# A change to a kernel

A Trainium2 kernel in raw Bass. Each change is traced through the code before it is run; then its result is given, and at the end why.

## The inputs

From the reference program:

~~~python
D_MODEL = 1024
BATCH = 1
SEQ = 256
DEPTH = 2
D_CONV = 256
CONV_WIDTH = 3
D_SSM = 256
SSM_GROUP = 16
N_SSM_GROUPS = D_SSM // SSM_GROUP
SSM_STATE = 64
DT_MIN = 1e-3
DT_MAX = 1e-1
N_Q_HEADS = 8
N_KV_HEADS = 2
HEAD_DIM = 64
D_ATTN = N_Q_HEADS * HEAD_DIM
D_KV = N_KV_HEADS * HEAD_DIM
WINDOW = 128
BLOCK = 128
N_BRANCH = 3
D_FF = 2816
ALPHA = (2 * DEPTH) ** 0.25
BETA = (8 * DEPTH) ** -0.25
LN_EPS = 1e-5
D_IN = 3 * D_CONV + D_SSM + D_ATTN + 2 * D_KV + N_BRANCH * D_MODEL
kernel_name = 'hybrid_gated_conv_s5_swa_macaron_deepnorm'
~~~

The reference program's inputs, by name, type and shape:

~~~text
x: float32 [1, 256, 1024]
ffn1_w_gate: float32 [2, 1024, 2816]
ffn1_w_up: float32 [2, 1024, 2816]
ffn1_w_down: float32 [2, 2816, 1024]
ln1_g: float32 [2, 1024]
ln1_b: float32 [2, 1024]
w_in: float32 [2, 1024, 4864]
conv_w: float32 [2, 3, 256]
conv_b: float32 [2, 256]
ssm_a_re: float32 [2, 16, 64]
ssm_a_im: float32 [2, 16, 64]
ssm_log_dt: float32 [2, 16]
ssm_b_re: float32 [2, 16, 64, 16]
ssm_b_im: float32 [2, 16, 64, 16]
ssm_c_re: float32 [2, 16, 16, 64]
ssm_c_im: float32 [2, 16, 16, 64]
ssm_d: float32 [2, 256]
ssm_w_glu: float32 [2, 256, 256]
attn_sinks: float32 [2, 8]
w_br_conv: float32 [2, 256, 1024]
w_br_ssm: float32 [2, 256, 1024]
w_br_attn: float32 [2, 512, 1024]
w_out: float32 [2, 1024, 1024]
ln2_g: float32 [2, 1024]
ln2_b: float32 [2, 1024]
ffn2_w_gate: float32 [2, 1024, 2816]
ffn2_w_up: float32 [2, 1024, 2816]
ffn2_w_down: float32 [2, 2816, 1024]
ln3_g: float32 [2, 1024]
ln3_b: float32 [2, 1024]
~~~

## The kernel

This version passes the check below. Parts that the changes do not touch are left out, as marked.

~~~python
import math
from contextlib import ExitStack
import concourse.bass as bass
from concourse import mybir
F32 = mybir.dt.float32
F32R = mybir.dt.float32r
BF16 = mybir.dt.bfloat16
ALU = mybir.AluOpType
ACT = mybir.ActivationFunctionType
AX = mybir.AxisListType
P = 128
DEPTH, D, SEQ, DFF = 2, 1024, 256, 2816
KC = D // P
# ... lines 14 to 19 stand in the diff
FFN_CHUNKS = 3 * STEPS
PROJ_CHUNKS = 19
MIX_CHUNKS = PROJ_CHUNKS + 8
LAYER_CHUNKS = 2 * FFN_CHUNKS + MIX_CHUNKS
MIX0 = FFN_CHUNKS
FFN0 = (0, FFN_CHUNKS + MIX_CHUNKS)
KV, QA, QB, UU, CC, HH, BB, GATE0 = range(8)
BRANCH = (19, 20, 21, 23)
OUT = (22, 24, 25, 26)
BRANCH_BANKS = ((0, 1, 2), (4, 5, 6), (7, 4, 5), (4, 5, 6))
OFF_B, OFF_C, OFF_H, OFF_U, OFF_Q, OFF_K, OFF_G = 0, 256, 512, 768, 1024, 1536, 1792
HD, HEADS = 64, 8
# ... lines 32 to 43 left out
LANDED = [16 * sum(DMAS[_j] for _j in range(_k % SLOTS, _k + 1, SLOTS)) for _k in range(LAYER_CHUNKS)]
LANDED_LAYER = [16 * sum(DMAS[_s::SLOTS]) for _s in range(SLOTS)]
# ... lines 46 to 48 left out
class Events:
    def __init__(self, sem, layer, before=0, unit=1):
        self.sem, self.layer, self.before, self.unit = sem, layer, before, unit
    def at(self, l, n):
        return l * (self.layer * self.unit) + (n + self.before) * self.unit
class Chain:
    def __init__(self, layer):
        self.layer, self.n, self.base = layer, 0, 0
    def enter(self, l):
        self.before = self.n
        self.base = l * self.layer
    def leave(self):
        assert self.n - self.before == self.layer, (self.n - self.before, self.layer)
# ... lines 62 to 64 left out
def trunk(nc, x, ffn1_w_gate, ffn1_w_up, ffn1_w_down, ln1_g, ln1_b, w_in, conv_w, conv_b,
# ... lines 66 to 69 left out
    with ctx:
        def sb(name, shape, dt=F32):
            return ctx.enter_context(nc.sbuf_tensor(name, shape, dt))
        def overlay(first, second):
# ... lines 74 to 78 left out
            return over + kept if held is second else kept + over
        raw = [sb(f"raw{s}", [P, CHUNK]) for s in range(SLOTS)]
        w_hi = [sb(f"w_hi{s}", [P, CHUNK], F32R) for s in range(SLOTS)]
        w_lo = [sb(f"w_lo{s}", [P, CHUNK], F32R) for s in range(SLOTS)]
        xT = sb("xT", [P, KC, 2, SEQ], F32R)
        ax = sb("ax", [P, NT, D])
        gates, res, xTf, gb = overlay(
            [("gates", [P, 3, KC, SEQ], F32)],
            [("res", [P, NT, D], F32), ("xTf", [P, KC, SEQ], F32), ("gb", [P, 2, D], F32)])
        probsT, rows_hi, rows_lo = overlay(
            [("probsT", [P, 2 * HEADS, P], F32)],
            [("rows_hi", [P, 2, 2, SEQ], F32R), ("rows_lo", [P, 2, 2, SEQ], F32R)])
        S1, y_attn = overlay([("S1", [P, HEADS, 2 * P], F32)], [("y_attn", [P, 4, 2, SEQ], F32R)])
        S0, b_in, b_blk, c_in = overlay(
            [("S0", [P, HEADS, P], F32)],
            [("b_in", [P, 2, STATE_TILES, 16], F32), ("b_blk", [P, 2, STATE_TILES, 32], F32),
             ("c_in", [P, 2, 2, 2, HD], F32)])
        bTz, y_cs = overlay([("bTz", [P, STATE_TILES, 2, P], F32)], [("y_cs", [P, 4, 2, SEQ], F32R)])
        td, act, hid = overlay([("td", [P, 2, 2, SEQ], F32)], [("act", [P, 2, SEQ], F32), ("hid", [P, 2, SEQ], F32)])
        qT, cv_c, cv_h = overlay([("qT", [P, 4, SEQ], F32)], [("cv_c", [P, 2, SEQ], F32), ("cv_h", [P, 2, SEQ], F32)])
        kz = sb("kz", [P, 2, SEQ])
        vz = sb("vz", [P, 2, 2, P])
        mask = sb("mask", [P, 2 * P])
        sinks = sb("sinks", [P, HEADS])
        mx = sb("mx", [P, 2, HEADS])
        negm = sb("negm", [P, 2, HEADS])
        esink = sb("esink", [P, 2, HEADS])
        psum_p = sb("psum_p", [P, 2, HEADS])
        rden = sb("rden", [P, 2, HEADS])
        rot_c = sb("rot_c", [P, STATE_TILES, SEQ])
        rot_s = sb("rot_s", [P, STATE_TILES, SEQ])
# ... lines 110 to 115 stand in the diff
        cv_z = sb("cv_z", [P, 2, SEQ + 2])
        ln_rows = td[:, 0].rearrange("p a t -> p (a t)")[0:N_LN, 0:P]
        small_rows = td[:, 1].rearrange("p a t -> p (a t)")[0:N_SMALL, 0:P]
        dt_rows = td[:, 1].rearrange("p a t -> p (a t)")[ROW_DT:ROW_DT + 16, P:P + 2]
        lnT = sb("lnT", [P, 6, DEPTH, KC])
        smallT = sb("smallT", [P, N_SMALL])
        sc, bnst, mv, veps, rstd = overlay(
            [("sc", [P, 7, STATE_TILES], F32)],
            [("bnst", [P, NT, 2, 6], F32), ("mv", [P, NT, 2], F32), ("veps", [P, NT], F32), ("rstd", [P, NT], F32)])
        ln_cur = sb("ln_cur", [P, 6, KC])
        in_cur = sb("in_cur", [P, 3, STATE_TILES])
# ... lines 127 to 130 left out
        ident = sb("ident", [P, P])
# ... lines 132 to 134 left out
        ps = ctx.enter_context(nc.psum_tensor("ps", [P, 8, 512], F32))
        acc = ps[:, 0:4, :].rearrange("p (t h) n -> p t h n", t=NT)
        def sem(name):
            return ctx.enter_context(nc.semaphore(name))
        x_landed, small_landed, out_stored = sem("x_landed"), sem("small_landed"), sem("out_stored")
        landed = [sem(f"landed{s}") for s in range(SLOTS)]
# ... lines 141 to 145 left out
        rows_made, pro_tp, pro_small = (
            sem("rows_made"), sem("pro_tp"), sem("pro_small"))
        hi_made = Events(sem("hi_made"), LAYER_CHUNKS)
        lo_made = Events(sem("lo_made"), LAYER_CHUNKS, before=SLOTS)
        used = Events(sem("used"), LAYER_CHUNKS, before=SLOTS)
        silu_made = Events(sem("silu_made"), 2 * STEPS)
        h_made = Events(sem("h_made"), 2 * STEPS)
        h_hi = Events(sem("h_hi"), 2 * STEPS)
        h_lo = Events(sem("h_lo"), 2 * STEPS)
        res_made = Events(sem("res_made"), 3 * NT)
        var_made = Events(sem("var_made"), 3 * NT)
# ... lines 157 to 166 stand in the diff
        in_made = Events(sem("in_made"), 1)
        state_act = Events(sem("state_act"), 4)
        state_dve = Events(sem("state_dve"), 2)
        coef_made = Events(sem("coef_made"), 2)
        cur_made = Events(sem("cur_made"), 1)
        bblk_made = Events(sem("bblk_made"), 1)
# ... lines 173 to 178 stand in the diff
        negm_made = Events(sem("negm_made"), 1)
        exp_made = Events(sem("exp_made"), 1)
        rden_made = Events(sem("rden_made"), 1)
        probs_made = Events(sem("probs_made"), 2)
        pT_done = Events(sem("pT_done"), 6)
        pT_made = Events(sem("pT_made"), 6)
        pv_done = Events(sem("pv_done"), 2)
        ya_hi = Events(sem("ya_hi"), 2)
        ya_lo = Events(sem("ya_lo"), 2)
        bu_done = Events(sem("bu_done"), 4)
        bu_made = Events(sem("bu_made"), 4)
# ... lines 190 to 211 left out
        def cols(slot):
            return slot[:, :].rearrange("p (c n) -> p c n", c=KC)
        def wide(slot):
            return slot[:, :].rearrange("p (c n) -> p c n", c=2)
        block = ctx.enter_context(nc.Block())
        @block.sync
        def _(sp):
            sp.dma_start(res[:, :, :], x[0].rearrange("(t p) d -> p t d", p=P)).then_inc(x_landed, 16)
            sp.sem_inc(lo_made.sem, SLOTS)
            sp.sem_inc(used.sem, SLOTS)
            def load(l, k, parts, slot=None):
                slot = k % SLOTS if slot is None else slot
                sp.wait_ge(lo_made.sem, lo_made.at(l, k - SLOTS + 1))
                sp.sem_inc(carried, 1)
                for dst, src in parts(raw[slot]):
                    sp.dma_start(dst, src).then_inc(landed[slot], 16)
# ... lines 228 to 233 left out
            def load_norm(l, g, b):
                for n, v in enumerate((g, b)):
# ... lines 236 to 251 left out
            def q_columns(l, a):
                def parts(r):
                    src = at_layer(w_in, l).rearrange("(c p) n -> p c n", p=P)
                    for m in range(2):
                        for hf in range(2):
                            c0, to = OFF_Q + (4 * hf + 2 * a + m) * HD, (2 * m + hf) * HD
                            yield cols(r)[:, :, to:to + HD], src[:, :, c0:c0 + HD]
                return parts
            def branch_columns(l, j):
                def parts(r):
                    n = slice(256 * j, 256 * j + 256)
                    yield cols(r)[:, 0:2, :], at_layer(w_br_conv, l).rearrange("(c p) n -> p c n", p=P)[:, :, n]
                    yield cols(r)[:, 2:4, :], at_layer(w_br_ssm, l).rearrange("(c p) n -> p c n", p=P)[:, :, n]
                    for hf in range(2):
                        src = at_layer(w_br_attn, l)[hf * 256:hf * 256 + 256]
                        yield cols(r)[hf * HD:hf * HD + HD, 4:8, :], src.rearrange("(m p) n -> p m n", p=HD)[:, :, n]
                return parts
            with sp.Fori(0, DEPTH) as l:
                def params_and_norm1():
                    sp.wait_ge(ax_made.sem, ax_made.at(l, 0))
                    small = layer_landed.sem
                    for n, v in enumerate((ssm_b_re, ssm_b_im)):
                        sp.dma_start(b_in[:, n], v[bass.ds(l, 1)].rearrange(
                            "a (t g) s c -> (a g s) t c", g=2)).then_inc(small, 16)
                    for n, v in enumerate((ssm_c_re, ssm_c_im)):
# ... lines 277 to 284 left out
                for k, c0 in ((KV, OFF_K), (QA, None), (QB, None), (UU, OFF_U), (CC, OFF_C), (HH, OFF_H), (BB, OFF_B)):
                    load(l, MIX0 + k, q_columns(l, k - QA) if c0 is None else columns(w_in, l, c0))
# ... lines 287 to 299 left out
                    load_norm(l, ln2_g, ln2_b)
                def norm3():
                    sp.wait_ge(ax_made.sem, ax_made.at(l, 2 * NT))
                    load_norm(l, ln3_g, ln3_b)
                load_ffn(l, 1, ffn2_w_gate, ffn2_w_up, ffn2_w_down, norm2, nothing, norm3)
            for t in range(NT):
                sp.wait_ge(x_made.sem, x_made.at(DEPTH - 1, 2 * NT + t + 1))
                sp.dma_start(out[0, t * P:t * P + P, :], res[:, t, :]).then_inc(out_stored, 16)
            sp.wait_ge(out_stored, 16 * NT)
        @block.tensor
        def _(pe):
# ... lines 311 to 325 stand in the diff
                for t in tiles:
                    for c in range(2):
                        tok = slice(t * P, t * P + P)
                        for left, right, first in ((rows_hi, h, True), (rows_hi, w, False), (rows_lo, h, False)):
                            for n in range(2):
                                last = mm(acc[:, t, n, :], left[:, buf, c, tok], right[:, c, n * 512:n * 512 + 512],
                                          start=start and first and c == 0, stop=stop and left is rows_lo and c == 1,
                                          skip_group_check=True)
                return last
            def both_done(last):
# ... lines 336 to 344 stand in the diff
                for t in range(NT):
                    for h in range(2):
                        mm(acc[:, t, h, :], zero_b[:, 0:P], zero_b[:, :], start=True, stop=False,
                           skip_group_check=True)
# ... lines 349 to 356 stand in the diff
                    take(l, k0 + i * 3 - 1)
                    pe.wait_ge(silu_made.sem, silu_made.at(l, s0 + i))
                    project(2, 4)
                    take(l, k0 + i * 3)
                    pe.wait_ge(h_made.sem, h_made.at(l, s0 + i))
                    project(0, 5)
                    take(l, k0 + i * 3 + 1)
                    pe.wait_ge(h_lo.sem, h_lo.at(l, s0 + i))
                with pe.Fori(1, STEPS - 1) as i:
                    step(i)
# ... lines 367 to 374 left out
            def norm_transposes(l, norm):
                for t in range(NT):
                    pe.wait_ge(xn_made.sem, xn_made.at(l, norm * NT + t + 1))
                    transposes(l, norm, t, res)
# ... lines 379 to 384 left out
            nc.tensor.transpose(ps[:, 0, 0:N_LN], ln_rows, ident[0:N_LN, 0:N_LN])
            nc.tensor.transpose(ps[:, 0, P:P + N_SMALL], small_rows, ident[0:N_SMALL, 0:N_SMALL]).then_inc(pro_tp, 1)
            pe.wait_ge(pro_small, 1)
            for t in range(NT):
                for h in range(2):
                    mm(acc[:, t, h, :], zero_b[:, 0:P], zero_b[:, :], start=True, stop=False, skip_group_check=True)
            with pe.Fori(0, DEPTH) as l:
                ffn(l, 0, 0)
                norm_transposes(l, 0)
                def chunk(k):
                    take(l, MIX0 + k)
                    if k >= 2:
                        pe.wait_ge(proj_read.sem, proj_read.at(l, k - 1))
                    if k != KV:
# ... lines 399 to 416 stand in the diff
                        pe.wait_ge(bu_made.sem, bu_made.at(l, q))
                    for t in range(2 * q, 2 * q + 2):
                        for ri in range(2):
                            last = mm(ps[:, t % 2, ri * SEQ:ri * SEQ + SEQ], bTz[:, t, ri, :], uT[:, t // 4, :],
                                      start=True, stop=True)
                    last.then_inc(bu_done.sem, 1)
                def output_states(q):
                    pe.wait_ge(xre_made.sem, xre_made.at(l, q + 1))
                    pe.wait_ge(xim_made.sem, xim_made.at(l, q + 1))
                    ct = q // 2
                    for t in range(2 * q, 2 * q + 2):
                        for ri in range(2):
                            last = mm(ps[:, 2, ct * SEQ:ct * SEQ + SEQ], cTz[:, t, ri, :], sw[:, ri, t % 2, :],
                                      start=t % 4 == 0 and ri == 0, stop=t % 4 == 3 and ri == 1)
                    last.then_inc(c_done.sem, 1)
                def transpose_probs(S, parts, g0, first):
                    for g in range(parts):
# ... lines 434 to 436 left out
                        for n in range(4):
                            i = 4 * g + n
                            src = S[:, i // 2, (i % 2) * P:(i % 2) * P + P] if parts == 4 else S[:, i, :]
                            last = nc.tensor.transpose(ps[:, b, n * P:n * P + P], src, ident[:, :])
                        last.then_inc(pT_done.sem, 1)
                def attend(blk):
                    pe.wait_ge(pT_made.sem, pT_made.at(l, 4 if blk else 6))
                    for m in range(4):
                        terms = [(j, kb) for j in range(2) for kb in range(blk + 1)]
                        for n, (j, kb) in enumerate(terms):
                            head = m + 4 * j
                            i = 2 * head + kb if blk else head
# ... lines 449 to 457 stand in the diff
                    for ri in range(2):
                        n = (2 * u + ri) * P
# ... lines 460 to 470 stand in the diff
                last.then_inc(scores_done.sem, 1)
                for head in range(HEADS):
                    last = mm(ps[:, 6 + head // 4, (head % 4) * P:(head % 4) * P + P],
                              qT[:, head % 4, 0:P], kz[:, head // 4, 0:P], start=True, stop=True)
                last.then_inc(scores_done.sem, 1)
                chunk(CC)
                chunk(HH)
                pe.wait_ge(s_made.sem, s_made.at(l, 2))
                input_states(0)
                chunk(BB)
                chunk(7)
                input_states(1)
                chunk(8)
                output_states(0)
                chunk(9)
# ... lines 486 to 488 left out
                chunk(10)
                output_states(1)
                attend(1)
                chunk(11)
# ... lines 493 to 495 left out
                chunk(12)
# ... lines 497 to 499 left out
                chunk(13)
                chunk(14)
                output_states(3)
                chunk(15)
                pe.wait_ge(gelu_made.sem, gelu_made.at(l, 1))
                pe.wait_ge(glu_landed.sem, glu_landed.at(l, 1))
                for co in range(2):
                    for c in range(2):
                        last = mm(ps[:, 0, co * SEQ:co * SEQ + SEQ], w_glu[:, c, co * P:co * P + P], sw[:, 0, c, :],
                                  start=c == 0, stop=c == 1)
                last.then_inc(glu_done.sem, 1)
                chunk(16)
                chunk(17)
                chunk(18)
                def branch(j):
                    k = MIX0 + BRANCH[j]
                    take(l, k)
                    h, w = cols(w_hi[k % SLOTS]), cols(w_lo[k % SLOTS])
                    for b, (y, kc, yc) in enumerate(((y_cs, (0, 1), 0), (y_cs, (2, 3), 0), (y_attn, (4, 5, 6, 7), 4))):
# ... lines 519 to 521 left out
                        elif j == 1 and b < 2:
                            pe.wait_ge(proj_read.sem, proj_read.at(l, PROJ_CHUNKS))
                        elif j == 2 and b:
                            pe.wait_ge(br_read.sem, br_read.at(l, 3 + b))
                        elif j == 3:
                            pe.wait_ge(br_read.sem, br_read.at(l, 8 if b == 0 else 9))
                        for m in range(2):
                            o = ps[:, BRANCH_BANKS[j][b], m * SEQ:m * SEQ + SEQ]
                            n = slice(m * P, m * P + P)
                            for c in kc:
                                mm(o, h[:, c, n], y[:, c - yc, 0, :], start=c == kc[0], stop=False)
                                mm(o, h[:, c, n], y[:, c - yc, 1, :], start=False, stop=False)
                                last = mm(o, w[:, c, n], y[:, c - yc, 0, :], start=False, stop=c == kc[-1])
                    last.then_inc(used.sem, 1)
                def output(j, tiles=range(NT)):
# ... lines 537 to 539 left out
                    return accumulate(k % SLOTS, j % 2, start=j == 0, stop=j == 3, tiles=tiles)
# ... lines 541 to 557 left out
        def _(sc_):
            act_ = nc.scalar.activation
            def split(l, k, slot=None, land=None):
                s = k % SLOTS if slot is None else slot
                n = LANDED[k] if land is None else land
                sc_.wait_ge(landed[s], l * LANDED_LAYER[s] + n)
                sc_.wait_ge(used.sem, used.at(l, k - SLOTS + 1))
                nc.scalar.copy(w_hi[s][:, :], raw[s][:, :]).then_inc(hi_made.sem, 1)
            def silu(l, n, k):
                sc_.wait_ge(used.sem, used.at(l, k + 1))
                act_(act[:, :, :], ps[:, 4, :].rearrange("p (m t) -> p m t", m=2), ACT.Silu).then_inc(silu_made.sem, 1)
            def hidden_hi(l, n, k, buf=0):
                sc_.wait_ge(h_made.sem, h_made.at(l, n))
                sc_.wait_ge(used.sem, used.at(l, k + 1))
                nc.scalar.copy(rows_hi[:, buf], hid[:, :, :]).then_inc(h_hi.sem, 1)
            def discretise(l):
                sc_.wait_ge(in_made.sem, in_made.at(l, 1))
                act_(sc[:, 0, :], in_cur[:, 2, :], ACT.Exp).then_inc(state_act.sem, 1)
                sc_.wait_ge(state_dve.sem, state_dve.at(l, 1))
                act_(st_cur[:, 0], sc[:, 1, :], ACT.Exp).then_inc(state_act.sem, 1)
                sc_.wait_ge(state_dve.sem, state_dve.at(l, 2))
                act_(st_cur[:, 2], sc[:, 2, :], ACT.Sin).then_inc(state_act.sem, 1)
                act_(sc[:, 3, :], sc[:, 2, :], ACT.Sin, scale=0.5).then_inc(state_act.sem, 1)
            def ffn(l, f, ahead):
# ... lines 582 to 588 left out
                def step(i, last):
                    hidden_hi(l, s0 + i, k0 + i * 3 - 2)
                    split(l, k0 + i * 3 + 1, 1, LANDED[k0 + 1] + i * 16)
                    silu(l, i + 1, k0 + i * 3 - 1)
                    split(l, k0 + i * 3 + 2, 2, LANDED[k0 + 2] + i * 16)
                    if not last:
                        split(l, k0 + i * 3 + 3, 0, LANDED[k0] + i * 16 + 16)
                step(1, False)
                if not f:
                    discretise(l)
                with sc_.Fori(2, STEPS - 1) as i:
# ... lines 600 to 621 stand in the diff
                dma(small_rows[row:row + 16, :],
                    v.rearrange("l (t g) s -> (l t) (g s)", g=2)).then_inc(small_landed, 16)
            dma(small_rows[ROW_CW:ROW_CW + 12, :],
                conv_w.rearrange("l w (c p) -> (l w c) p", p=P)).then_inc(small_landed, 16)
            for row, v in ((ROW_CB, conv_b), (ROW_D, ssm_d)):
                dma(small_rows[row:row + 4, :], v.rearrange("l (c p) -> (l c) p", p=P)).then_inc(small_landed, 16)
# ... lines 628 to 638 stand in the diff
                split(l, MIX0 + 1)
                norm(l, 0, 0)
                def bank(k):
                    return ps[:, 4 + k % 2, :]
                def read(k, dst):
                    sc_.wait_ge(used.sem, used.at(l, MIX0 + k + 1))
                    nc.scalar.copy(dst, bank(k).rearrange("p (m t) -> p m t", m=2)).then_inc(proj_read.sem, 1)
                def gate(k):
                    sc_.wait_ge(used.sem, used.at(l, MIX0 + k + 1))
                    g = k - GATE0
                    act_(gates[:, g // 4, 2 * (g % 4):2 * (g % 4) + 2, :], bank(k).rearrange("p (m t) -> p m t", m=2),
                         ACT.Sigmoid).then_inc(proj_read.sem, 1)
                def states(q):
                    sc_.wait_ge(bu_done.sem, bu_done.at(l, q + 1))
                    if q:
                        sc_.wait_ge(xre_made.sem, xre_made.at(l, q))
                        sc_.wait_ge(xim_made.sem, xim_made.at(l, q))
                    nc.scalar.copy(bu[:, :, :, :], ps[:, 0:2, :].rearrange("p b (r t) -> p b r t", r=2)
                                   ).then_inc(bu_made.sem, 1)
                def probs_out(g0, n):
                    for g in range(g0, g0 + n):
                        sc_.wait_ge(pT_done.sem, pT_done.at(l, g + 1))
                        i = 4 * (g - g0)
                        nc.scalar.copy(probsT[:, i:i + 4, :], ps[:, 6 + g % 2, :].rearrange("p (c n) -> p c n", c=4)
                                       ).then_inc(pT_made.sem, 1)
                def attn_hi(n, blk):
                    sc_.wait_ge(pv_done.sem, pv_done.at(l, n))
                    nc.scalar.copy(y_attn[:, :, 0, blk * P:blk * P + P], ps[:, 3, :].rearrange("p (m q) -> p m q", m=4)
# ... lines 667 to 677 stand in the diff
                c_ps = ps[:, 1, :].rearrange("p (u r q h c) -> p u r q h c", u=2, r=2, q=4, h=2)
                for q in range(4):
                    rows_ = slice(32 * q, 32 * q + 32)
                    nc.scalar.copy(bTz[rows_, q::4, :, :], b_ps[rows_])
                for u in range(2):
                    for q in range(4):
                        for h in range(2):
                            half, n = slice(HD * h, HD * h + HD), 32 * q + 16 * h
# ... lines 686 to 691 stand in the diff
                split(l, MIX0 + 5)
                read(UU, uT[:, :, :])
                split(l, MIX0 + 6)
                read(CC, cv_c[:, :, :])
                split(l, MIX0 + 7)
                sc_.wait_ge(negm_made.sem, negm_made.at(l, 1))
                for blk, S in ((1, S1), (0, S0)):
                    for head in range(HEADS):
                        act_(S[:, head, :], S[:, head, :], ACT.Exp, bias=negm[:, blk, head:head + 1],
                             accum_out=psum_p[:, blk, head:head + 1])
                    if blk:
# ... lines 703 to 706 left out
                sc_.wait_ge(ax_made.sem, ax_made.at(l, NT))
# ... lines 708 to 730 left out
                sc_.wait_ge(yc_made.sem, yc_made.at(l, 1))
                nc.scalar.copy(y_cs[:, 0:2, 0, :], cv_h[:, :, :]).then_inc(yc_hi.sem, 1)
                gate(14)
                split(l, MIX0 + 17)
                sc_.wait_ge(yd_made.sem, yd_made.at(l, 1))
                act_(sw[:, 0], td[:, 0], ACT.Gelu_apprx_tanh).then_inc(gelu_made.sem, 1)
                gate(15)
                split(l, MIX0 + 18)
                sc_.wait_ge(glu_done.sem, glu_done.at(l, 1))
# ... lines 740 to 742 left out
                sc_.wait_ge(ys_made.sem, ys_made.at(l, 1))
                nc.scalar.copy(y_cs[:, 2:4, 0, :], td[:, 1]).then_inc(ys_hi.sem, 1)
# ... lines 745 to 748 left out
                def sum_hi_(j):
                    sc_.wait_ge(sum_made.sem, sum_made.at(l, j + 1))
                    if j >= 2:
                        sc_.wait_ge(used.sem, used.at(l, MIX0 + OUT[j - 2] + 1))
                    nc.scalar.copy(rows_hi[:, j % 2], hid[:, :, :]).then_inc(sum_hi.sem, 1)
# ... lines 754 to 764 left out
                norm(l, 0, 1)
                ffn(l, 1, True)
                norm(l, 0, 2)
        @block.gpsimd
        def _(pool):
            links = Chain(POOL_LINKS)
            tt, memset = nc.gpsimd.tensor_tensor, nc.gpsimd.memset
            for tile in (ident[:, :], mask[:, :], zero_b[:, :], kz[:, :, :], vz[:, :, :, :],
# ... lines 773 to 777 left out
            nc.gpsimd.affine_select(out=ident[:, :], in_=ident[:, :], compare_op=ALU.not_equal, fill=1.0,
# ... lines 779 to 792 left out
            def norm(l, norm_):
                for t in range(NT):
                    pool.wait_ge(var_made.sem, var_made.at(l, norm_ * NT + t + 1))
                    tt(rstd[:, t:t + 1], veps[:, t:t + 1], mhalf[:, :], ALU.pow).then_inc(rstd_made.sem, 1)
                pool.wait_ge(gb_landed.sem, gb_landed.at(l, 2 * norm_ + 2))
                for t in range(NT):
                    pool.wait_ge(tp_made.sem, tp_made.at(l, norm_ * NT + t + 1))
# ... lines 800 to 802 left out
                for t in range(NT):
                    pool.wait_ge(x_made.sem, x_made.at(l, norm_ * NT + t + 1))
                    tt(ax[:, t, :], res[:, t, :], alpha[:, :].to_broadcast([P, D]), ALU.mult).then_inc(ax_made.sem, 1)
            with pool.Fori(0, DEPTH) as l:
# ... lines 807 to 809 left out
                while n < SEQ:
                    k = min(STATE_TILES, 512 // n)
                    for t in range(0, STATE_TILES, k):
                        tl = slice(t, t + k)
# ... lines 814 to 822 left out
                        tt(rot_c[:, tl, n:2 * n], t0, t1, ALU.subtract).then_inc(pool_chain, 1)
# ... lines 824 to 832 left out
                norm(l, 0)
                def turn_in(q):
                    tl = slice(2 * q, 2 * q + 2)
# ... lines 836 to 842 left out
                    tt(sw[:, 1], tp[:, 0], tp[:, 1], ALU.subtract).then_inc(wim_made.sem, 1)
                def turn_out(q):
                    tl = slice(2 * q, 2 * q + 2)
# ... lines 846 to 850 left out
                    tt(sw[:, 1], tp[:, 0], tp[:, 1], ALU.add).then_inc(xim_made.sem, 1)
# ... lines 852 to 854 left out
                pool.wait_ge(proj_read.sem, proj_read.at(l, HH + 1))
                tt(cv_z[:, :, 2:SEQ + 2], cv_c[:, :, :], cv_h[:, :, :], ALU.mult).then_inc(cz_made.sem, 1)
# ... lines 857 to 866 left out
                norm(l, 1)
                norm(l, 2)
                links.leave()
        @block.vector
        def _(dve):
            links = Chain(DVE_LINKS)
            tt, ts, stt = nc.vector.tensor_tensor, nc.vector.tensor_scalar, nc.vector.scalar_tensor_tensor
            copy = nc.vector.tensor_copy
            def f32(t):
                return t.bitcast(F32)
            def rest(l, k, slot=None):
                s = k % SLOTS if slot is None else slot
                dve.wait_ge(hi_made.sem, hi_made.at(l, k + 1))
                tt(w_lo[s][:, :], raw[s][:, :], f32(w_hi[s][:, :]), ALU.subtract).then_inc(lo_made.sem, 1)
# ... lines 881 to 887 left out
            def hidden_lo(l, n, buf=0):
                dve.wait_ge(h_hi.sem, h_hi.at(l, n))
                tt(rows_lo[:, buf], hid[:, :, :], f32(rows_hi[:, buf]), ALU.subtract).then_inc(h_lo.sem, 1)
            def ffn(l, f, ahead, early=None, late=None):
# ... lines 892 to 901 left out
                    rest(l, k0 + i * 3 + 2, 2)
                    hidden(l, s0 + 1 + i, k0 + i * 3)
                    if not last:
                        rest(l, k0 + i * 3 + 3, 0)
                step(1, False)
                if early:
                    early()
                with dve.Fori(2, STEPS - 1) as i:
                    step(i, False)
                if late:
# ... lines 912 to 921 stand in the diff
                        dve.wait_ge(used.sem, used.at(l, k + 1))
                    else:
                        dve.wait_ge(acc_done.sem, acc_done.at(l, norm_ + 1))
                    dve.wait_ge(ax_made.sem, ax_made.at(l, norm_ * NT + t + 1 - NT))
                    stt(res[:, t, :], ps[:, 2 * t:2 * t + 2, :].rearrange("p b n -> p (b n)"), scale, ax[:, t, :],
                        ALU.mult, ALU.add).then_inc(res_made.sem, 1)
                    dve.wait_ge(res_made.sem, res_made.at(l, norm_ * NT + t + 1))
                    for h in range(2):
                        last = nc.vector.bn_stats(bnst[:, t, h, :], res[:, t, h * 512:h * 512 + 512])
                    last.then_inc(dve_chain, 1)
                    dve.wait_ge(dve_chain, links.next())
                    dve.sem_inc(carried, 1)
                    nc.vector.bn_aggr(mv[:, t, :], bnst[:, t, :, :]).then_inc(dve_chain, 1)
                    dve.wait_ge(dve_chain, links.next())
                    ts(veps[:, t:t + 1], mv[:, t, 1:2], EPS, None, ALU.add).then_inc(var_made.sem, 1)
                    dve.wait_ge(rstd_made.sem, rstd_made.at(l, norm_ * NT + t + 1))
                    ts(res[:, t, :], res[:, t, :], mv[:, t, 0:1], rstd[:, t:t + 1], ALU.subtract, ALU.mult
# ... lines 939 to 956 stand in the diff
            last.then_inc(rows_made, 1)
            dve.wait_ge(pro_tp, 1)
            copy(lnT[:, :, :, :].rearrange("p n l c -> p (n l c)"), ps[:, 0, 0:N_LN])
            copy(smallT[:, :], ps[:, 0, P:P + N_SMALL]).then_inc(pro_small, 1)
            dve.wait_ge(pro_small, 1)
            with dve.Fori(0, DEPTH) as l:
                links.enter(l)
                rest(l, 0)
                rest(l, 1)
                copy(ln_cur[:, :, :], lnT[:, :, bass.ds(l, 1), :].rearrange("p n a c -> p n (a c)"))
                copy(cw_cur[:, :, :].rearrange("p w c -> p (w c)"), smallT[:, bass.ds(l * 6 + ROW_CW, 6)])
                copy(cb_cur[:, :], smallT[:, bass.ds(l * 2 + ROW_CB, 2)])
                copy(d_cur[:, :], smallT[:, bass.ds(l * 2 + ROW_D, 2)])
                states = smallT[:, 0:ROW_CW].rearrange("p (n l t) -> p n l t", n=3, l=DEPTH)
                copy(in_cur[:, :, :], states[:, :, bass.ds(l, 1), :].rearrange("p n a t -> p n (a t)")
                     ).then_inc(in_made.sem, 1)
                def discretise():
# ... lines 974 to 983 left out
                    dve.wait_ge(dve_chain, after(ts(sc[:, 5, :], sc[:, 5, :], ROUND, None, ALU.subtract)))
# ... lines 985 to 995 left out
                    copy(rot_c[:, :, 0], cos)
                    copy(rot_s[:, :, 0], sin).then_inc(cur_made.sem, 1)
                    tt(sc[:, 6, :], mag, sin, ALU.mult)
                    dve.wait_ge(dve_chain, after(tt(sc[:, 5, :], mag, cos, ALU.mult)))
                    dve.wait_ge(dve_chain, after(ts(sc[:, 5, :], sc[:, 5, :], 1.0, None, ALU.subtract)))
                    for o, a, b, op in ((coef_r, 5, 6, ALU.add), (coef_i, 6, 5, ALU.subtract)):
# ... lines 1002 to 1005 left out
                        if o is coef_r:
                            dve.wait_ge(coef_made.sem, coef_made.at(l, 1))
                def input_matrices():
# ... lines 1009 to 1021 left out
                    for g in range(2):
                        half = slice(HD * g, HD * g + HD)
                        tt(b_blk[half, 0, :, 16 * g:16 * g + 16], prod[0][half], prod[1][half], ALU.subtract)
# ... lines 1025 to 1028 left out
                norm(l, 0, MIX0 - 1, 0.5)
                rest(l, MIX0 + 1)
                def turn_in(q):
                    tl = slice(2 * q, 2 * q + 2)
# ... lines 1033 to 1040 left out
                    tt(sw[:, 0], td[:, 0], td[:, 1], ALU.add).then_inc(dve_chain, 1)
                    dve.wait_ge(dve_chain, links.next())
                def scan(q):
                    dve.wait_ge(wim_made.sem, wim_made.at(l, q + 1))
                    for ri in range(2):
                        for t in range(2):
                            last = nc.vector.tensor_tensor_scan(
                                bu[:, t, ri, :], st_cur[:, 0, 2 * q + t:2 * q + t + 1].to_broadcast([P, SEQ]),
                                sw[:, ri, t, :], 0.0, ALU.mult, ALU.add)
                    last.then_inc(z_made.sem, 1)
                def turn_out(q):
                    tl = slice(2 * q, 2 * q + 2)
# ... lines 1053 to 1056 left out
                    tt(sw[:, 0], td[:, 0], td[:, 1], ALU.subtract).then_inc(xre_made.sem, 1)
                def scaled_scores(S, n, bank, keys):
# ... lines 1059 to 1061 left out
                    src = ps[:, bank:bank + HEADS * k // 512, :].rearrange("p b (h k) -> p (b h) k", k=k)
                    stt(S[:, :, :], src, HD ** -0.5, band, ALU.mult, ALU.add).then_inc(s_made.sem, 1)
                def attn_rest(n, blk):
                    dve.wait_ge(ya_hi.sem, ya_hi.at(l, n))
                    tok = slice(blk * P, blk * P + P)
                    tt(y_attn[:, :, 1, tok], ps[:, 3, :].rearrange("p (m q) -> p m q", m=4),
                       f32(y_attn[:, :, 0, tok]), ALU.subtract).then_inc(ya_lo.sem, 1)
# ... lines 1069 to 1082 left out
                def sum_rest(j):
                    dve.wait_ge(sum_hi.sem, sum_hi.at(l, j + 1))
                    tt(rows_lo[:, j % 2], hid[:, :, :], f32(rows_hi[:, j % 2]), ALU.subtract).then_inc(sum_lo.sem, 1)
# ... lines 1086 to 1089 left out
                scaled_scores(S1, 1, 0, slice(0, 2 * P))
                scaled_scores(S0, 2, 6, slice(P, 2 * P))
# ... lines 1092 to 1118 left out
                dve.wait_ge(proj_read.sem, proj_read.at(l, BB + 1))
                for c in range(2):
                    y = cv_c[:, c, :]
                    ts(y, cv_z[:, c, 0:SEQ], cw_cur[:, 0, c:c + 1], cb_cur[:, c:c + 1], ALU.mult, ALU.add).then_inc(dve_chain, 1)
                    dve.wait_ge(dve_chain, links.next())
                    for w in (1, 2):
                        stt(y, cv_z[:, c, w:w + SEQ], cw_cur[:, w, c:c + 1], y, ALU.mult, ALU.add).then_inc(dve_chain, 1)
# ... lines 1126 to 1141 left out
                tt(y_cs[:, 0:2, 1, :], cv_h[:, :, :], f32(y_cs[:, 0:2, 0, :]), ALU.subtract).then_inc(yc_lo.sem, 1)
                dve.wait_ge(c_done.sem, c_done.at(l, 4))
                for c in range(2):
                    last = stt(td[:, 0, c, :], uT[:, c, :], d_cur[:, c:c + 1], ps[:, 2, c * SEQ:c * SEQ + SEQ],
# ... lines 1146 to 1150 left out
                tt(td[:, 1], sw[:, 0], td[:, 0], ALU.mult).then_inc(ys_made.sem, 1)
                lo(19)
                dve.wait_ge(ys_hi.sem, ys_hi.at(l, 1))
                tt(y_cs[:, 2:4, 1, :], td[:, 1], f32(y_cs[:, 2:4, 0, :]), ALU.subtract).then_inc(ys_lo.sem, 1)
                lo(20)
                lo(21)
                dve.wait_ge(proj_read.sem, proj_read.at(l, PROJ_CHUNKS))
# ... lines 1158 to 1171 left out
                norm(l, 1, FFN0[1] - 1, 1.0)
                rest(l, FFN0[1] + 1)
                ffn(l, 1, True)
                norm(l, 2, LAYER_CHUNKS - 1, 0.5)
# ... lines 1176 to 1180 left out
def kernel(**inputs):
# ... lines 1182 to 1190 left out
    args.append(nc.dram_tensor("out", (1, SEQ, D), F32, kind="ExternalOutput").ap())
    trunk(nc, *args)
    return run_bass_kernel_spmd(nc, [arrays], core_ids=[0]).results[0]["out"]
~~~

## The check

Each version is built for the chip and then run in the instruction-level simulator with its race detector on. The run must end, and the outputs must be finite and agree with the reference within bounds. A version can fail by a data race, a semaphore race, a deadlock, NaN or inf, wrong values, a read of memory that it has not written, or a refusal by the build. The simulator fills memory that was never written with NaN and refuses most reads of bytes that still belong to an earlier tile.

## Change 1, to the kernel above

~~~diff
--- before.py
+++ after.py
@@ -14,6 +14,7 @@
 NT = SEQ // P
 ALPHA = (2 * DEPTH) ** 0.25
 EPS = 1e-5
+UPPER_FIRST = (4, 5, 6, 7, 0, 1, 2, 3)
 SLOTS = 3
 CHUNK = 2048
 STEPS = DFF // 256
@@ -110,6 +111,7 @@
         bu = sb("bu", [P, 2, 2, SEQ])
         sw = sb("sw", [P, 2, 2, SEQ])
         tp = sb("tp", [P, 2, 2, SEQ])
+        k_tok = sw[:, 0, :, 0:P]
         uT = sb("uT", [P, 2, SEQ])
         cTz = sb("cTz", [P, STATE_TILES, 2, P])
         cv_b, w_glu = overlay([("cv_b", [P, 2, SEQ], F32)], [("w_glu", [P, 2, 256], F32)])
@@ -157,10 +159,11 @@
         rstd_made = Events(sem("rstd_made"), 3 * NT)
         xn_made = Events(sem("xn_made"), 3 * NT)
         tp_made = Events(sem("tp_made"), 3 * NT, before=NT)
+        tp_upper = Events(sem("tp_upper"), 3, before=1)
         xTf_dve = Events(sem("xTf_dve"), 3, before=NT)
         xTf_act = Events(sem("xTf_act"), 3 * NT, before=NT)
-        x_hi = Events(sem("x_hi"), 3 * NT, before=NT)
-        x_lo = Events(sem("x_lo"), 3 * NT, before=NT)
+        x_hi = Events(sem("x_hi"), 3 * 3, before=3)
+        x_lo = Events(sem("x_lo"), 3 * 3, before=3)
         x_made = Events(sem("x_made"), 3 * NT)
         acc_done = Events(sem("acc_done"), 3)
         ax_made = Events(sem("ax_made"), 3 * NT, before=NT)
@@ -173,6 +176,9 @@
         bcT_done = Events(sem("bcT_done"), 1)
         bcT_made = Events(sem("bcT_made"), 1)
         rot_made = Events(sem("rot_made"), 1)
+        k_made = Events(sem("k_made"), 1)
+        kT_done = Events(sem("kT_done"), 1)
+        kz_made = Events(sem("kz_made"), 1)
         proj_read = Events(sem("proj_read"), PROJ_CHUNKS)
         scores_done = Events(sem("scores_done"), 2)
         s_made = Events(sem("s_made"), 2)
@@ -311,15 +317,17 @@
             mm = nc.tensor.matmul
             def take(l, k):
                 pe.wait_ge(lo_made.sem, lo_made.at(l, k + 1))
-            def project(slot, bank, done=None):
+            def project(slot, bank, l=None, fresh=None):
                 h, w = cols(w_hi[slot]), cols(w_lo[slot])
                 for m in range(2):
                     o = ps[:, bank, m * SEQ:m * SEQ + SEQ]
-                    for c in range(KC):
+                    for i, c in enumerate(UPPER_FIRST):
+                        if fresh is not None and m == 0 and c in (4, 0):
+                            pe.wait_ge(x_lo.sem, x_lo.at(l, 3 * fresh - (1 if c else 0)))
                         n = slice(m * P, m * P + P)
-                        mm(o, h[:, c, n], xT[:, c, 0, :], start=c == 0, stop=False)
+                        mm(o, h[:, c, n], xT[:, c, 0, :], start=i == 0, stop=False)
                         mm(o, h[:, c, n], xT[:, c, 1, :], start=False, stop=False)
-                        last = mm(o, w[:, c, n], xT[:, c, 0, :], start=False, stop=c == KC - 1)
+                        last = mm(o, w[:, c, n], xT[:, c, 0, :], start=False, stop=i == KC - 1)
                 last.then_inc(used.sem, 1)
             def accumulate(slot, buf, start=False, stop=False, tiles=range(NT)):
                 h, w = wide(w_hi[slot]), wide(w_lo[slot])
@@ -336,9 +344,11 @@
                 last.then_inc(used.sem, 1)
             def transposes(l, norm, t, src):
                 b = 6 - 2 * t
-                for c in range(KC):
+                for c in UPPER_FIRST:
                     last = nc.tensor.transpose(ps[:, b + c // 4, (c % 4) * P:(c % 4) * P + P],
                                                src[:, t, c * P:c * P + P], ident[:, :])
+                    if t and c == KC - 1:
+                        last.then_inc(tp_upper.sem, 1)
                 last.then_inc(tp_made.sem, 1)
             def open_acc(l, n):
                 pe.wait_ge(res_made.sem, res_made.at(l, n))
@@ -349,8 +359,7 @@
             def ffn(l, f, norm):
                 k0, s0 = FFN0[f], f * STEPS
                 take(l, k0)
-                pe.wait_ge(x_lo.sem, x_lo.at(l, norm * NT))
-                project(0, 4)
+                project(0, 4, l, norm)
                 take(l, k0 + 1)
                 project(1, 5)
                 def step(i):
@@ -399,18 +408,17 @@
                         project((MIX0 + k) % SLOTS, 4 + k % 2)
                 def project_kv(slot, bank):
                     h, w = cols(w_hi[slot]), cols(w_lo[slot])
-                    o = ps[:, bank, 0:SEQ]
-                    for c in range(KC):
-                        mm(o, h[:, c, 0:P], xT[:, c, 0, :], start=c == 0, stop=False)
-                        mm(o, h[:, c, 0:P], xT[:, c, 1, :], start=False, stop=False)
-                        mm(o, w[:, c, 0:P], xT[:, c, 0, :], start=False, stop=c == KC - 1)
                     for t in range(NT):
-                        o = ps[:, bank, SEQ + t * P:SEQ + t * P + P]
+                        o = ps[:, bank, t * SEQ:t * SEQ + SEQ]
                         tok = slice(t * P, t * P + P)
-                        for c in range(KC):
-                            mm(o, xT[:, c, 0, tok], h[:, c, P:2 * P], start=c == 0, stop=False)
-                            mm(o, xT[:, c, 0, tok], w[:, c, P:2 * P], start=False, stop=False)
-                            last = mm(o, xT[:, c, 1, tok], h[:, c, P:2 * P], start=False, stop=c == KC - 1)
+                        for i, c in enumerate(UPPER_FIRST):
+                            if t == 0 and i == 0:
+                                pe.wait_ge(x_lo.sem, x_lo.at(l, 1))
+                            elif t and c in (4, 0):
+                                pe.wait_ge(x_lo.sem, x_lo.at(l, 2 if c else 3))
+                            mm(o, xT[:, c, 0, tok], h[:, c, :], start=i == 0, stop=False)
+                            mm(o, xT[:, c, 0, tok], w[:, c, :], start=False, stop=False)
+                            last = mm(o, xT[:, c, 1, tok], h[:, c, :], start=False, stop=i == KC - 1)
                     last.then_inc(used.sem, 1)
                 def input_states(q):
                     if q >= 1:
@@ -449,9 +457,6 @@
                             last = mm(ps[:, 3, m * P:m * P + P], vz[:, kb, j, :], probsT[:, i, :],
                                       start=n == 0, stop=n == len(terms) - 1)
                     last.then_inc(pv_done.sem, 1)
-                pe.wait_ge(x_lo.sem, x_lo.at(l, NT))
-                chunk(KV)
-                project_kv((MIX0 + KV) % SLOTS, 4)
                 pe.wait_ge(bblk_made.sem, bblk_made.at(l, 1))
                 pe.wait_ge(layer_landed.sem, layer_landed.at(l, 7))
                 for u in range(2):
@@ -460,11 +465,18 @@
                         nc.tensor.transpose(ps[:, 0, n:n + P], b_blk[:, ri, 4 * u:4 * u + 4, :], ident[:, :])
                         last = nc.tensor.transpose(ps[:, 1, n:n + P], c_in[:, u, ri, :, :], ident[:, :])
                 last.then_inc(bcT_done.sem, 1)
+                chunk(KV)
+                project_kv((MIX0 + KV) % SLOTS, 4)
                 chunk(QA)
+                pe.wait_ge(k_made.sem, k_made.at(l, 1))
+                for t in range(NT):
+                    last = nc.tensor.transpose(ps[:, 2, t * P:t * P + P], k_tok[:, t, :], ident[:, :])
+                last.then_inc(kT_done.sem, 1)
                 chunk(QB)
                 chunk(UU)
                 pe.wait_ge(proj_read.sem, proj_read.at(l, QB + 1))
                 pe.wait_ge(bcT_made.sem, bcT_made.at(l, 1))
+                pe.wait_ge(kz_made.sem, kz_made.at(l, 1))
                 for head in range(HEADS):
                     last = mm(ps[:, head // 2, (head % 2) * SEQ:(head % 2) * SEQ + SEQ],
                               qT[:, head % 4, P:2 * P], kz[:, head // 4, :], start=True, stop=True)
@@ -600,22 +612,25 @@
                     step(i, False)
                 step(STEPS - 1, True)
                 hidden_hi(l, s0 + STEPS, k0 + FFN_CHUNKS - 3, 1)
-            def x_split(l, n, t):
-                sc_.wait_ge(xTf_act.sem, xTf_act.at(l, n))
+            def x_split(ks, t):
                 tok = slice(t * P, t * P + P)
-                nc.scalar.copy(xT[:, :, 0, tok], xTf[:, :, tok]).then_inc(x_hi.sem, 1)
+                nc.scalar.copy(xT[:, ks, 0, tok], xTf[:, ks, tok]).then_inc(x_hi.sem, 1)
             def norm(l, n0, norm_):
                 for t in range(NT):
                     n = norm_ * NT + t + 1
-                    sc_.wait_ge(tp_made.sem, tp_made.at(l, n))
+                    if t:
+                        sc_.wait_ge(tp_upper.sem, tp_upper.at(l, norm_ + 1))
+                    else:
+                        sc_.wait_ge(tp_made.sem, tp_made.at(l, n))
                     for c in range(4 * t, KC):
                         last = act_(xTf[:, c, t * P:t * P + P], ps[:, 6 - 2 * t + c // 4, (c % 4) * P:(c % 4 + 1) * P],
                                     ACT.Identity, scale=ln_cur[:, 2 * norm_, c:c + 1],
                                     bias=ln_cur[:, 2 * norm_ + 1, c:c + 1])
                     last.then_inc(xTf_act.sem, 1)
-                    if t:
-                        sc_.wait_ge(xTf_dve.sem, xTf_dve.at(l, norm_ + 1))
-                    x_split(l, n, t)
+                    sc_.wait_ge(xTf_act.sem, xTf_act.at(l, n))
+                    x_split(slice(4 * t, KC), t)
+                sc_.wait_ge(xTf_dve.sem, xTf_dve.at(l, norm_ + 1))
+                x_split(slice(0, 4), 1)
             dma = nc.scalar.dma_start
             dma(dt_rows[:, :], ssm_log_dt.rearrange("l (t g) -> (l t) g", g=2)).then_inc(small_landed, 16)
             for row, v in ((ROW_ARE, ssm_a_re), (ROW_AIM, ssm_a_im)):
@@ -628,11 +643,18 @@
             for n, v in enumerate((ln1_g, ln1_b, ln2_g, ln2_b, ln3_g, ln3_b)):
                 dma(ln_rows[16 * n:16 * n + 16, :], v.rearrange("l (c p) -> (l c) p", p=P)).then_inc(small_landed, 16)
             for t in range(NT):
-                sc_.wait_ge(tp_made.sem, tp_made.at(0, t + 1 - NT))
+                if t:
+                    sc_.wait_ge(tp_upper.sem, tp_upper.at(0, 0))
+                else:
+                    sc_.wait_ge(tp_made.sem, tp_made.at(0, 1 - NT))
                 nc.scalar.copy(xTf[:, 4:KC, t * P:t * P + P],
                                ps[:, 7 - 2 * t, :].rearrange("p (c n) -> p c n", c=4)).then_inc(xTf_act.sem, 1)
-                sc_.wait_ge(xTf_dve.sem, xTf_dve.at(0, t + 1 - NT))
-                x_split(0, t + 1 - NT, t)
+                if t == 0:
+                    sc_.wait_ge(xTf_dve.sem, xTf_dve.at(0, 1 - NT))
+                sc_.wait_ge(xTf_act.sem, xTf_act.at(0, t + 1 - NT))
+                x_split(slice(4 * t, KC), t)
+            sc_.wait_ge(xTf_dve.sem, xTf_dve.at(0, 0))
+            x_split(slice(0, 4), 1)
             with sc_.Fori(0, DEPTH) as l:
                 ffn(l, 0, False)
                 split(l, MIX0)
@@ -667,11 +689,10 @@
                                    ).then_inc(ya_hi.sem, 1)
                 split(l, MIX0 + 2)
                 sc_.wait_ge(used.sem, used.at(l, MIX0 + KV + 1))
-                nc.scalar.copy(kz[0:HD, 0, :], ps[0:HD, 4, 0:SEQ])
-                nc.scalar.copy(kz[HD:P, 1, :], ps[HD:P, 4, 0:SEQ])
-                v = ps[:, 4, SEQ:2 * SEQ].rearrange("p (b n) -> p b n", b=2)
-                nc.scalar.copy(vz[:, :, 0, 0:HD], v[:, :, 0:HD])
-                nc.scalar.copy(vz[:, :, 1, HD:P], v[:, :, HD:P]).then_inc(proj_read.sem, 1)
+                kv = ps[:, 4, :].rearrange("p (b n) -> p b n", b=2)
+                nc.scalar.copy(k_tok, kv[:, :, 0:P]).then_inc(k_made.sem, 1)
+                nc.scalar.copy(vz[:, :, 0, 0:HD], kv[:, :, P:P + HD])
+                nc.scalar.copy(vz[:, :, 1, HD:P], kv[:, :, P + HD:2 * P]).then_inc(proj_read.sem, 1)
                 split(l, MIX0 + 3)
                 sc_.wait_ge(bcT_done.sem, bcT_done.at(l, 1))
                 b_ps = ps[:, 0, :].rearrange("p (u r s) -> p u r s", u=2, r=2)
@@ -686,6 +707,9 @@
                             nc.scalar.copy(cTz[half, 4 * u + q, 0, n:n + 16], c_ps[half, u, 0, q, h, :])
                             last = nc.scalar.mul(cTz[half, 4 * u + q, 1, n:n + 16], c_ps[half, u, 1, q, h, :], -1.0)
                 last.then_inc(bcT_made.sem, 1)
+                sc_.wait_ge(kT_done.sem, kT_done.at(l, 1))
+                nc.scalar.copy(kz[0:HD, 0, :], ps[0:HD, 2, 0:SEQ])
+                nc.scalar.copy(kz[HD:P, 1, :], ps[HD:P, 2, 0:SEQ]).then_inc(kz_made.sem, 1)
                 read(QA, qT[:, 0:2, :])
                 split(l, MIX0 + 4)
                 read(QB, qT[:, 2:4, :])
@@ -912,10 +936,10 @@
                     late()
                 step(STEPS - 1, True)
                 hidden_lo(l, s0 + STEPS, 1)
-            def x_rest(l, n, t):
+            def x_rest(l, n, ks, t):
                 dve.wait_ge(x_hi.sem, x_hi.at(l, n))
                 tok = slice(t * P, t * P + P)
-                tt(xT[:, :, 1, tok], xTf[:, :, tok], f32(xT[:, :, 0, tok]), ALU.subtract).then_inc(x_lo.sem, 1)
+                tt(xT[:, ks, 1, tok], xTf[:, ks, tok], f32(xT[:, ks, 0, tok]), ALU.subtract).then_inc(x_lo.sem, 1)
             def norm(l, norm_, k, scale):
                 def normalised(t):
                     if t:
@@ -939,18 +963,20 @@
                        ).then_inc(xn_made.sem, 1)
                 normalised(0)
                 normalised(1)
-                x_rest(l, norm_ * NT + 1, 0)
+                x_rest(l, norm_ * 3 + 1, slice(0, KC), 0)
                 dve.wait_ge(tp_made.sem, tp_made.at(l, norm_ * NT + 2))
                 for c in range(4):
                     last = ts(xTf[:, c, P:2 * P], ps[:, 4, c * P:c * P + P],
                               ln_cur[:, 2 * norm_, c:c + 1], ln_cur[:, 2 * norm_ + 1, c:c + 1], ALU.mult, ALU.add)
                 last.then_inc(xTf_dve.sem, 1)
-                x_rest(l, norm_ * NT + 2, 1)
+                x_rest(l, norm_ * 3 + 2, slice(4, KC), 1)
+                x_rest(l, norm_ * 3 + 3, slice(0, 4), 1)
             for t in range(NT):
                 dve.wait_ge(tp_made.sem, tp_made.at(0, t + 1 - NT))
                 copy(xTf[:, 0:4, t * P:t * P + P], ps[:, 6 - 2 * t, :].rearrange("p (c n) -> p c n", c=4)
                      ).then_inc(xTf_dve.sem, 1)
-                x_rest(0, t + 1 - NT, t)
+                x_rest(0, t - 2, slice(4 * t, KC), t)
+            x_rest(0, 0, slice(0, 4), 1)
             dve.wait_ge(small_landed, 16 * 12)
             for g in range(2):
                 last = copy(small_rows[ROW_DT:ROW_DT + 16, g * HD:g * HD + HD], dt_rows[:, g:g + 1].to_broadcast([16, HD]))
~~~

### Trace

1. Hunks in order.
- `UPPER_FIRST` is a new chunk order, 4..7 then 0..3.
- `k_tok` is a [128, 2, 128] view of `sw[:, 0]`.
- `tp_upper` is new (3 per layer, 1 before). `x_hi` and `x_lo` go to 9 per layer with 3 before.
- `k_made`, `kT_done` and `kz_made` are new.
- `project` takes `l, fresh`, and now waits for `x_lo` inside the loop.
- `transposes` is reordered and raises `tp_upper` at c == 7 of t = 1.
- `ffn` drops its own `x_lo` wait.
- `project_kv` becomes token-major in bank 4 with three `x_lo` waits.
- The `x_lo` wait before `chunk(KV)` goes, and the KV block moves behind the `bcT` transposes.
- Two K transposes into bank 2 are added, with a `kz_made` wait before the scores.
- On ScalarE, `x_split`, `norm`, the prologue, the KV read-out and the `kz` copies change.
- On VectorE, `x_rest`, `norm` and the prologue change.

2. `tp_upper` counts. The prologue raises 1, and `tp_upper.at(0, 0)` = 1. Norm 0 of layer 0 waits for `at(0, 1)` = 2, norm 2 for 4, and norm 0 of layer 1 for 3 + 2 = 5. In the order 4,5,6,7,0,1,2,3, c == 7 is the fourth transpose, and the `then_inc(tp_made...)` after the loop sits on c = 3. The two increments are on different instructions, so the counts agree.

3. `x_hi` and `x_lo` counts. The ScalarE prologue splits t=0 whole (1), t=1 upper (2), t=1 lower (3). VectorE waits with n = -2, -1, 0, which `before=3` turns into 1, 2, 3. In layer 0, norm 0 gives 4, 5, 6 and norm 2 gives 10, 11, 12. Layer 1 starts from 9 + 3 = 12. In `project`, fresh = 0 waits for `at(l, -1)` = 2 at c = 4 and `at(l, 0)` = 3 at c = 0; for l = 1 these are 11 and 12. If the second FFN passes norm 2 (the call is left out), the waits are `at(l, 5)` and `at(l, 6)`, the last two parts of norm 1. All match.

4. Is `xTf` ready when split? In `norm`, t = 0 has all eight chunks from ScalarE (`range(4 * t, KC)`) and waits on `xTf_act`. The t = 1 upper part is ScalarE's too. The lower part waits for `xTf_dve`. VectorE's lower rest waits on the third `x_hi`, which comes after `xTf_dve`, so its same-engine read-after-write has a semaphore path. In the prologue, t = 0 waits for `xTf_dve` 1 and `xTf_act` 1, and the lower t = 1 part for `xTf_dve` 2. This is sound.

5. Could ScalarE read a bank that TensorE is writing after `tp_upper`? For t = 1, b = 4. Upper chunks lie in bank 5 and lower ones in bank 4. ScalarE reads `6 - 2 * t + c // 4` = 5 (the prologue reads `7 - 2 * t` = 5) while c = 0..3 go to bank 4. The banks differ, so there is no conflict here.

6. The moved wait in `ffn`. `project(0, 4, l, norm)` begins in bank 4 after the second part of `x_lo`. Behind a norm that increment sits on `x_rest(l, norm_ * 3 + 2, ...)`, which VectorE issues after the four `ts` reads of `ps[:, 4, ...]`; in the prologue it sits on `x_rest(0, t - 2, ...)` for t = 1, after the `copy` from bank 4. The Trainium skill's PSUM page gives VectorE a strict FIFO queue, so those reads precede the increment. Bank 5 was read by ScalarE before `x_hi` part 2. The FFN start is covered.

7. The same question for `project_kv`. The t = 0 pass waits only for `x_lo.at(l, 1)`, then writes `o = ps[:, bank, t * SEQ:...]` = bank 4, columns 0 to 255, with `start=i == 0`. Operands: `xT[..., tok]` for tokens 0..127 is complete after part 1. The output bank needs its own check. VectorE's order in `norm` is `x_rest(l, norm_ * 3 + 1, slice(0, KC), 0)`, which raises `x_lo` to part 1; then the wait on `tp_made`; then four `ts` reading `ps[:, 4, c * P:c * P + P]`. Those reads come after the increment that releases TensorE. They read chunks 0..3 of token tile 1, which `transposes` with b = 4 left in bank 4.

8. Is there another path that holds TensorE back?
- `take(l, MIX0)` needs the rest of chunk MIX0. `rest` calls raise one counter in order, and `rest(l, MIX0 + 1)` directly follows `norm(l, 0, MIX0 - 1, 0.5)`, so the rest of MIX0 comes before the norm.
- In `chunk`, `proj_read` is waited only for k >= 2, and KV is 0.
- `bblk_made` comes from `input_matrices`. Its call is left out, but the next printed line is the norm, and nothing printed of VectorE's work between norm and `rest(l, MIX0 + 1)` raises it.
- `layer_landed` is raised by DMAs and does not follow VectorE's bank 4 reads.
- `xTf_dve` is waited by ScalarE only; its result reaches TensorE through part 3 of `x_lo`, waited in the t = 1 pass.

The removed `pe.wait_ge(x_lo.sem, x_lo.at(l, NT))` was the edge from those reads to the bank 4 write.

9. Would they really meet? For layer 0, part 1 is count 4. TensorE has eight transposes for t = 1 and eight for `bcT`, while VectorE waits for ScalarE's eight activations and the split before `x_rest` part 1. TensorE then plausibly stands at the `x_lo >= 4` wait. When it passes, TensorE writes bank 4 and VectorE, with `tp_made` already up, reads bank 4. The first t = 0 matmul overwrites columns 0..255, which hold chunks 0 and 1. The PSUM page also makes a TensorE write against a VectorE read in one bank and quadrant a collision. Both layers have it.

10. The K path. `k_tok` is written after `used`, and `kT_done` follows `k_made`. Bank 2 belongs to the accumulator of t = 1, read before `xn_made`, which TensorE waited for. Scores write bank 2 only after `kz_made`. ScalarE waits for `kT_done` after `bcT_made`; TensorE reaches the K transposes through QA, whose chunk needs neither, so there is no cycle. `sw` is rewritten by `turn_in` only after the input states, later than `s_made`. Scratch uses of `sw` in left-out lines cannot be checked.

11. K and V layout. Each output is [128 tokens, 256]; K is columns 0..127, V 128..255. Transposing gives [K channel, token], so `kz` halves match heads, and `vz` slices `P:P + HD` and `P + HD:2 * P` are right. Operands are legal.

12. Weighing. The counters agree and no cycle appears. The fault is in `project_kv`: its t = 0 pass may write bank 4 while VectorE has yet to read the transposes there, with no ordering edge. Wrong values could follow, but the race detector should meet the unordered pair first, in layer 0. The forecast is a data race on PSUM bank 4.

Verdict before the run: it fails with a data race (chance of passing: 5 in 100).

### Result

The version failed with a data race.

~~~text
PsumBankConflict: PSUM bank conflict (core 0): DVE READ(ps) and the earlier PE WRITE(ps) both use PSUM bank 4, partitions 0-31, and nothing orders them: the earlier instruction is PE instruction #1377 and engine DVE is only synchronized with PE instructions through #1358.
Prior Instruction I-1109 :  PE Matmult out=[dt.float32@ps_set+2048:[[4096, 128], [1, 256]]] in=[dt.float32r@w_lo0_set+1792:[[2048, 128], [1, 256]], dt.float32r@xT_set+3584:[[4096, 128], [1, 128]]] start_tensor_calc=False stop_tensor_calc=False tile_size=(128, 128) tile_position=(0, 0) 
Current Instruction I-4652 : DVE TensorScalarPtr wait:S[tp_made]>=R[DVE_tmp_4649] out=[dt.float32@xTf_set+128:[[2048, 128], [1, 128]]] in=[dt.float32@ps_set+2048:[[4096, 128], [1, 128]], dt.float32@ln_cur_set:[[48, 128], [1, 1]], dt.float32@ln_cur_set+8:[[48, 128], [1, 1]]] op0=AluOpType.mult reverse0=False op1=AluOpType.add reverse1=False apply_transpose=False is_tensor_scalar_addr=False is_scalar_tensor_tensor=False is_tensor_tensor_scan=False negate_second_output=False 
~~~

## Trying a fix

Step 7 found it: PE #1377, a `project_kv` matmul, and the DVE `ts` read in `norm` share bank 4; DVE is synchronized only through #1358. The projection needs a bank drained before `x_lo` part 1: bank 6 qualifies and preserves the early start, unlike waiting for part 2.

~~~diff
--- before.py
+++ after.py
@@ -467,5 +467,5 @@
                 last.then_inc(bcT_done.sem, 1)
                 chunk(KV)
-                project_kv((MIX0 + KV) % SLOTS, 4)
+                project_kv((MIX0 + KV) % SLOTS, 6)
                 chunk(QA)
                 pe.wait_ge(k_made.sem, k_made.at(l, 1))
@@ -690,5 +690,5 @@
                 split(l, MIX0 + 2)
                 sc_.wait_ge(used.sem, used.at(l, MIX0 + KV + 1))
-                kv = ps[:, 4, :].rearrange("p (b n) -> p b n", b=2)
+                kv = ps[:, 6, :].rearrange("p (b n) -> p b n", b=2)
                 nc.scalar.copy(k_tok, kv[:, :, 0:P]).then_inc(k_made.sem, 1)
                 nc.scalar.copy(vz[:, :, 0, 0:HD], kv[:, :, P:P + HD])
~~~

ScalarE alone reads bank 6 for token tile 0, before `x_hi` part 1 and hence `x_lo` part 1. QB enters bank 4 only after part 3, behind the VectorE reads. The scores reuse bank 6 after `proj_read` for QB, which follows the K and V read-out. No count changes. Left-out uses of bank 6 or of `sw` behind `k_tok`, and a second fault the first one hid, remain risks, but look small. Chance of passing: 86 in 100.

The patched version passed the check.

The pass confirms that with K and V in bank 6 the race is gone in both layers, and that the split waits and `k_tok` hold in the simulator; the patched version was not run on a chip. It cures the fault, adds no order and gives up no part of the change. "ScalarE alone reads bank 6" holds in `norm`; the prologue's `copy` from `ps[:, 6 - 2 * t, :]` at t = 0 is VectorE's.

## Why change 1 failed

A wait that shows the operands ready does not show the output bank free. In the first version `pe.wait_ge(x_lo.sem, x_lo.at(l, NT))` stood before `chunk(KV)`, and its last increment followed VectorE's reads.

By the PSUM page, a TensorE write and a VectorE read in one bank and quadrant at the same time raise `PSUM_COLLISION` on trn2. Overwritten transposes would also give wrong values.

The trace in hindsight. The forecast was right, by the real cause. Step 7 decided it, by setting the order of VectorE's reads against the increment that releases the t = 0 pass. Step 8 closed the other paths, partly on a left-out line: the call of `input_matrices` is not printed. The failing run settles that doubt: the matmul ran before VectorE's read, which a path from that read to the matmul would have prevented. Step 9 offered the overlap only as plausible; the run confirms PE ahead of the read, though the message does not name the layer. Recounted and holding: `tp_upper` 1, 2, 4, 5; `x_lo` 4 for part 1 in layer 0; eight transposes for `bcT`. Step 10 left the scratch uses of `sw` open; the patched version keeps `k_tok` there and passed, so the run found no conflict in them.

To carry over. When one wait for a whole result is split into earlier partial waits, check that each partial count, or another wait on the way, also follows the last read of the PSUM bank the released instructions write, not only that their operands are ready.
